# A change to a kernel

A Trainium2 kernel in Tile for eight cores. Each change is traced through the code before it is run; then its result is given, and at the end why.

## The inputs

From the reference program:

~~~python
D_MODEL = 1024
BATCH = 1
SEQ = 1024
DEPTH = 1
HEAD_DIM = 64
N_HEADS_DIL = 8
DIL_WIDTH = N_HEADS_DIL * HEAD_DIM
N_HEADS_DIFF = 4
DIFF_WIDTH = N_HEADS_DIFF * 2 * HEAD_DIM
MIX_WIDTH = DIL_WIDTH + DIFF_WIDTH
IN_WIDTH = 3 * MIX_WIDTH
DILATIONS = ((128, 1), (512, 4), (2048, 16))
BAND = 128
N_BUCKETS = 32
MAX_DISTANCE = 2048
N_BIAS_HEADS = N_HEADS_DIL + N_HEADS_DIFF
D_FF = -(-8 * D_MODEL // (3 * 256)) * 256
Q_BLOCK = 128
EPS = 1e-6
SUBLN_EPS = 1e-5
NEG = -1e30
kernel_name = "hybrid_dilated_diffattn_block"
_drawn_inputs = setup_float32
def setup_float32(seed: int = 0) -> dict:
    key = jax.random.key(0)
    ks = jax.random.split(key, 12)
    f32 = jnp.float32
    x = jax.random.normal(ks[0], (BATCH, SEQ, D_MODEL), f32)
    g_attn = 1.0 + 0.01 * jax.random.normal(ks[1], (DEPTH, D_MODEL), f32)
    w_in = jax.random.normal(ks[2], (DEPTH, D_MODEL, IN_WIDTH), f32) * D_MODEL ** -0.5
    w_out = jax.random.normal(ks[3], (DEPTH, MIX_WIDTH, D_MODEL), f32) * MIX_WIDTH ** -0.5
    rel_bias = 0.1 * jax.random.normal(ks[4], (N_BUCKETS, N_BIAS_HEADS), f32)
    lambda_qk = 0.1 * jax.random.normal(ks[5], (DEPTH, 4, HEAD_DIM), f32)
    subln_g = 1.0 + 0.01 * jax.random.normal(ks[6], (DEPTH, 2 * HEAD_DIM), f32)
    g_ffn = 1.0 + 0.01 * jax.random.normal(ks[7], (DEPTH, D_MODEL), f32)
    w_gate_up = jax.random.normal(ks[8], (DEPTH, D_MODEL, 2 * D_FF), f32) * D_MODEL ** -0.5
    w_down = jax.random.normal(ks[9], (DEPTH, D_FF, D_MODEL), f32) * D_FF ** -0.5
    g_final = 1.0 + 0.01 * jax.random.normal(ks[10], (D_MODEL,), f32)
    return {"x": x, "g_attn": g_attn, "w_in": w_in, "w_out": w_out,
            "rel_bias": rel_bias, "lambda_qk": lambda_qk, "subln_g": subln_g,
            "g_ffn": g_ffn, "w_gate_up": w_gate_up, "w_down": w_down,
            "g_final": g_final}
def setup_float32(seed=0):
    import zlib
    import numpy as np
    out = dict(_drawn_inputs(seed))
    spreads = {}
    factors = {'g_attn': 5.237, 'subln_g': 8.0, 'g_ffn': 8.0, 'g_final': 5.848}
    for name, (base, spread) in spreads.items():
        noise = np.random.default_rng([zlib.crc32(name.encode()), seed]).standard_normal(out[name].shape)
        drawn = base * np.exp(spread * noise) if base else spread * noise
        out[name] = __import__('jax').numpy.asarray(drawn.astype(out[name].dtype))
    for name, factor in factors.items():
        out[name] = (out[name] * factor).astype(out[name].dtype)
    return out
def setup_inputs():
    return {k: jnp.asarray(v).astype(jnp.bfloat16) for k, v in setup_float32(0).items()}
~~~

## The kernel

This version passes the check below. Parts that the changes do not touch are left out, as marked.

~~~python
import math
from contextlib import ExitStack
import numpy as np
import ml_dtypes
import concourse.bass as bass
from concourse import mybir
from concourse.kernels.custom_comms.mesh import (
    tile_mesh_allgather_device,
    tile_mesh_alltoall_device,
)
BF = mybir.dt.bfloat16
HF = mybir.dt.float16
F32 = mybir.dt.float32
ACT = mybir.ActivationFunctionType
ALU = mybir.AluOpType
AX = mybir.AxisListType
P = 128
D = 1024
S = 1024
DFF = 2816
NFT = DFF // P
NEG = -1e30
NEARLY = 9
NDN = 9
G8 = [list(range(8))]
LAM_INIT = 0.8 - 0.6 * math.exp(0.0)
def input_shard_spec():
    return {}
def _bucket(n):
    n = np.maximum(n, 0)
    nf = np.maximum(n, 1).astype(np.float32)
    large = 16 + (
        np.log(nf / np.float32(16)) / np.float32(math.log(2048 / 16)) * np.float32(16)
    ).astype(np.int32)
    return np.where(n < 16, n, np.minimum(large, 31))
def _onehot(dists, dil, lo, hi):
    m = np.asarray(dists)
    out = np.zeros((33, m.size), np.float32)
    ok = (m >= lo) & (m <= hi)
    b = _bucket(m * dil)
    for i in range(m.size):
        out[b[i] if ok[i] else 32, i] = 1.0
    return out
# ... lines 44 to 46 left out
SEGS = {}
NV = 2304
def _vectors():
    both = []
    for row, group in enumerate((
        (("T1", V1, 1, 128), ("B1", V1[::-1], 1, 128), ("T2", V1, 4, 128), ("B2", V1[::-1], 4, 128),
         ("T3", V3, 16, 128), ("B3", V3[::-1], 16, 128)),
        (("T4", V4, 1, 1 << 20), ("B4", V4[::-1], 1, 1 << 20)),
    )):
        off, parts = 0, []
        for name, d, dil, hi in group:
            SEGS[name] = row * NV + off
            off += d.size
            parts.append(_onehot(d, dil, 0, hi))
        parts.append(np.zeros((33, NV - off), np.float32))
        both.append(np.concatenate(parts, 1))
    return np.stack(both, 1).reshape(33, 2 * NV)
def _consts():
    ident = np.eye(P, dtype=np.float32)
    perm2 = np.zeros((P, 4, P), np.float32)
    mask2 = np.zeros((P, 2, 4, 4), np.float32)
    for l in range(P):
        for r in range(4):
            perm2[l, r, 4 * (l % 32) + r] = 1
        mask2[l, :, l // 32, :] = 1
    perm3 = np.zeros((P, 8, P), np.float32)
    mask3 = np.zeros((P, 8, 8), np.float32)
    for p in range(P):
        hi, l = p // 64, p % 64
        for r8 in range(8):
            perm3[p, r8, 16 * (l % 8) + 8 * hi + r8] = 1
        mask3[p, l // 8, :] = 1
    return np.concatenate(
        [ident, ident[::-1], np.kron(np.eye(2), np.eye(64)[::-1]), perm2.reshape(P, -1), perm3.reshape(P, -1), mask2.reshape(P, -1), mask3.reshape(P, -1)], 1
    )
def kernel(tc, ins, outs):
# ... lines 83 to 86 left out
    oh_d = nc.inline_tensor(oh_np.astype(ml_dtypes.bfloat16), name="onehot_c")
    cn_np = _consts().astype(ml_dtypes.bfloat16)
    cn_d = nc.inline_tensor(cn_np, name="const_c")
    NCN = cn_np.shape[1]
    pid = nc.partition_id()
    vec_d = nc.dram_tensor("vec_scratch", [2, NV], BF)
    v_d = nc.dram_tensor("v_scratch", [S, 64], HF)
    with (
        nc.allow_non_contiguous_dma(reason="small vectors"),
        tc.tile_pool(name="keep", bufs=1, side="left") as keep,
        tc.tile_pool(name="ps", bufs=2, space=bass.MemoryType.PSUM) as psp,
        ExitStack() as rstack_l,
    ):
        def ps(tag, shape, dt=F32, name="ps"):
            return psp.tile(shape, dt, tag="ps" + tag, name=name)
        def rstd_of(pool, ssq, n, eps, name, rb=1):
            t0 = pool.tile([P, ssq.shape[1]], F32, name=name + "a", tag=name + "a", bufs=rb)
            t1 = pool.tile([P, ssq.shape[1]], F32, name=name + "b", tag=name + "b", bufs=rb)
            nc.gpsimd.tensor_scalar(out=t0[:], in0=ssq, scalar1=1.0 / n, scalar2=eps, op0=ALU.mult, op1=ALU.add)
            nc.gpsimd.tensor_tensor(out=t1[:], in0=t0[:], in1=mhalf[:, 0 : ssq.shape[1]], op=ALU.pow)
            return t1
        wgu = [keep.tile([P, 8, 512], BF, name=f"wgu{c}") for c in range(NEARLY)]
        wo_dil = keep.tile([64, 8, D], BF, name="wo_dil")
        wo_dif = keep.tile([P, 4, D], BF, name="wo_dif")
        xo = keep.tile([P, D], BF, name="xo")
        gfin = keep.tile([P, D], BF, name="gfin")
        gffn = keep.tile([P, 8], BF, name="gffn")
        gsub = keep.tile([P, 1], BF, name="gsub")
        gsub8 = keep.tile([P, 1], F32, name="gsub8")
        lqk = keep.tile([P, 256], BF, name="lqk")
        nlam = keep.tile([P, 1], F32, name="nlam")
        cn = keep.tile([P, NCN], BF, name="cn")
        id16 = keep.tile([P, P], HF, name="id16")
# ... lines 120 to 123 left out
        perm2 = cn[:, o : o + 512].rearrange("p (r i) -> p r i", r=4)
        o += 512
        perm3 = cn[:, o : o + 1024].rearrange("p (r i) -> p r i", r=8)
        o += 1024
        mask2 = cn[:, o : o + 32]
        o += 32
        mask3 = cn[:, o : o + 64]
        mhalf = keep.tile([P, 4], F32, name="mhalf")
        nc.gpsimd.memset(mhalf[:], -0.5)
        wg = ins["w_gate_up"][0].rearrange("(k p) n -> p k n", p=P)
        def load_wgu(t, c, step=2):
            for gu in range(2):
                for k in range(0, 8, step):
                    nc.sync.dma_start(
                        out=t[:, k : k + step, gu * 256 : gu * 256 + 256],
                        in_=wg[:, k : k + step, gu * DFF + c * 256 : gu * DFF + (c + 1) * 256])
        rdif = keep.tile([P, 8, P], BF, name="rdif")
        rdil = keep.tile([64, 8, P], BF, name="rdil")
        rstack = ExitStack()
        att = rstack.enter_context(tc.tile_pool(name="att", bufs=1, side="right"))
        Qd = att.tile([65, S], HF, name="Qd")
        Kd = att.tile([65, S], HF, name="Kd")
        Qf = att.tile([65, S], HF, name="Qf")
        Kf = att.tile([65, S], HF, name="Kf")
        Vd = att.tile([P, 8, P], HF, name="Vd")
        Vf = att.tile([P, 8, 129], HF, name="Vf")
        V2 = att.tile([P, 4, 2, P], HF, name="V2")
        V3t = att.tile([P, 8, P], HF, name="V3t")
        TB12 = att.tile([P, 4, 256], BF, name="TB12")
        TB3 = att.tile([P, 2, 64], BF, name="TB3")
        T1 = TB12[:, 0]
        T2 = TB12[:, 2]
        T3 = TB3[:, 0]
        T4 = att.tile([P, S], BF, name="T4")
        B1 = att.tile([P, 256], BF, name="B1")
        B2 = att.tile([P, 256], BF, name="B2")
        B3 = att.tile([P, 64], BF, name="B3")
        B4 = att.tile([P, S], BF, name="B4")
        one16 = att.tile([1, 1], HF, name="one16")
        zz = att.tile([P, P], BF, name="zz")
        p3 = att.tile([P, 8, 2, 64], BF, name="p3")
        def junk():
            return att.tile([P, 512], F32, name="junk", tag="junk", bufs=2)
        mf = att.tile([P, 8], F32, name="mf")
        nmf = att.tile([P, 8], BF, name="nmf")
        m1 = att.tile([P, 8], F32, name="m1")
        m2 = att.tile([P, 2, 4], F32, name="m2")
        m3 = att.tile([P, 8], F32, name="m3")
# ... lines 172 to 176 left out
        def dif_max(qb, c0):
            n = (qb + 1) * P
            w = min(512, n - c0)
            s = ps("a", [P, 512], name="sf")
            nc.tensor.matmul(s[:, 0:w], lhsT=Qf[0:64, qb * P : (qb + 1) * P], rhs=Kf[0:64, c0 : c0 + w], start=True, stop=True)
            if c0 + w == n:
                acc = mf[:, qb : qb + 1]
            else:
                acc = att.tile([P, 1], F32, name="mpart", tag="mpart", bufs=4)[:]
            prev = mpart.pop(qb, -3.0e38)
            u0 = 896 - P * qb + c0
            nc.vector.tensor_tensor_reduce(
                out=junk()[:, 0:w], in0=s[:, 0:w], in1=B4[:, u0 : u0 + w], scale=1.0, scalar=prev,
                op0=ALU.add, op1=ALU.max, accum_out=acc)
            mpart[qb] = acc
        def dil_max1(qb):
            k0 = max(qb - 1, 0) * P
            w = (qb + 1) * P - k0
            s = ps("a", [P, 256], name="s1")
            nc.tensor.matmul(s[:, 0:w], lhsT=Qd[0:64, qb * P : (qb + 1) * P], rhs=Kd[0:64, k0 : k0 + w], start=True, stop=True)
            nc.vector.tensor_tensor_reduce(
                out=junk()[:, 0:w], in0=s[:, 0:w], in1=B1[:, 256 - w : 256], scale=1.0, scalar=-3.0e38,
                op0=ALU.add, op1=ALU.max, accum_out=m1[:, qb : qb + 1])
        def dil_max2(nb, r):
            w = P * (nb + 1)
            s = ps("a", [P, 256], name="s2")
            nc.tensor.matmul(s[:, 0:w], lhsT=Qs2[0:64, r, nb * P : nb * P + P], rhs=Ks2[0:64, r, 0:w], start=True, stop=True)
            nc.vector.tensor_tensor_reduce(
                out=junk()[:, 0:w], in0=s[:, 0:w], in1=B2[:, 256 - w : 256], scale=1.0, scalar=-3.0e38,
                op0=ALU.add, op1=ALU.max, accum_out=m2[:, nb, r : r + 1])
        def dil_max3():
            s3 = ps("a", [P, 8, 64], name="s3")
            for r in range(16):
                hh, r8 = r // 8, r % 8
                nc.tensor.matmul(s3[hh * 64 : hh * 64 + 64, r8, :], lhsT=Qs3[0:64, r, :], rhs=Ks3[0:64, r, :], start=True, stop=True)
            t3v = junk()[:].rearrange("p (a b) -> p a b", a=8)
            nc.vector.tensor_tensor(out=t3v, in0=s3[:], in1=B3[:].unsqueeze(1).to_broadcast([P, 8, 64]), op=ALU.add)
            nc.vector.tensor_reduce(out=m3[:], in_=t3v, axis=AX.X, op=ALU.max)
        def max_row(nm, Q, hf):
            pr = ps("d", [1, 512], name="prow")
            for b in range(4):
                nc.tensor.matmul(pr[:, b * P : (b + 1) * P], lhsT=nm[:, 4 * hf + b : 4 * hf + b + 1], rhs=ident, start=True, stop=True)
            nc.scalar.copy(Q[64:65, hf * 512 : hf * 512 + 512], pr[:])
        def dif_row(hf):
            nc.vector.tensor_scalar_mul(nmf[:, 4 * hf : 4 * hf + 4], mf[:, 4 * hf : 4 * hf + 4], -1.0)
            max_row(nmf, Qf, hf)
        PT = {}
        def dif_prob(hf, kb):
            q0 = max(P * kb, 512 * hf)
            w = 512 * hf + 512 - q0
            s = ps("b", [P, 512], name="stf")
            nc.tensor.matmul(s[:, 0:w], lhsT=flip, rhs=T4[:, q0 - P * kb : q0 - P * kb + w], start=True, stop=False)
            nc.tensor.matmul(s[:, 0:w], lhsT=Kf[:, kb * P : (kb + 1) * P], rhs=Qf[:, q0 : q0 + w], start=False, stop=True)
            pt = (phb if hf else att).tile([P, w], BF, name=f"pt{hf}_{kb}")
            nc.scalar.activation(pt[:], s[:, 0:w], ACT.Exp)
            PT[hf, kb] = (pt, q0)
        EA = {mybir.EngineType.PE, mybir.EngineType.DVE, mybir.EngineType.Activation, mybir.EngineType.SP, mybir.EngineType.Pool}
        EB = {mybir.EngineType.PE, mybir.EngineType.DVE, mybir.EngineType.Activation, mybir.EngineType.SP}
        with tc.tile_pool(name="pha", bufs=1, side="left") as pha, tc.manual_schedule(engines=EA):
            win = pha.tile([P, 8, 448], BF, name="win")
            wh = pha.tile([P, 8, 448], HF, name="wh")
            tab = pha.tile([33, 2, 2], BF, name="tab")
            oh = pha.tile([33, 2, NV], BF, name="oh")
            gat8 = pha.tile([8, P], BF, name="gat8")
            gat32 = pha.tile([P, 8], F32, name="gat32")
            xT = pha.tile([P, 8, S], HF, name="xT")
            xs = [pha.tile([P, D], BF, name=f"xt{t}") for t in range(8)]
            vec = pha.tile([2, NV], BF, name="vec")
            Bst = pha.tile([P, S], BF, name="Bst")
            wv = w_in[0].rearrange("(k p) n -> p k n", p=P)
            def load_x(t):
                nc.sync.dma_start(out=xs[t][:], in_=x[0, t * P : (t + 1) * P, :])
            def load_win(j, g):
                nc.sync.dma_start(out=win[:, :, j * 64 : (j + 1) * 64], in_=wv[:, :, bass.ds(pid * 64 + g * 512, 64)])
            def skew(row, name, *dims):
                return bass.AP(vec_d, SEGS[name], list(dims))
            nc.vector.memset(tab[:], 0.0)
            nc.vector.memset(tab[32:33, 0, 0:1], NEG)
            nc.vector.memset(tab[32:33, 1, 1:2], NEG)
            nc.scalar.dma_start(out=oh[:], in_=oh_d[:].rearrange("p (a n) -> p a n", a=2))
            nc.scalar.dma_start(out=cn[:, 0:384], in_=cn_d[:, 0:384])
            nc.scalar.dma_start(out=gat8[:], in_=ins["g_attn"][0].rearrange("(k p) -> k p", p=P))
            load_x(0)
            load_x(1)
            load_x(2)
            nc.sync.dma_start(out=tab[0:32, 0, 0:1], in_=ins["rel_bias"][:, bass.ds(pid, 1)])
            nc.sync.dma_start(out=tab[0:32, 1, 1:2], in_=ins["rel_bias"][:, bass.ds(pid // 2 + 8, 1)])
            load_x(3)
            load_win(2, 1)
            load_win(3, 4)
            load_win(0, 0)
            load_win(1, 3)
            for t in range(4, 8):
                load_x(t)
            load_win(4, 2)
            nc.sync.dma_start(out=win[:, :, 320:448], in_=wv[:, :, bass.ds((pid // 2) * P + 5 * 512, P)])
            for t_, v_ in ((Kd[64:65, :], 1.0), (Kf[64:65, :], 1.0), (Vf[:, :, 128:129], 1.0), (one16[:], 1.0)):
                nc.gpsimd.memset(t_, v_)
            def bias_vec(j, eng):
                c0, c1 = j * 512, min(j * 512 + 512, NV)
                pv = ps("d", [2, 512], name="pvec")
                for a in range(2):
                    nc.tensor.matmul(pv[:, 0 : c1 - c0], lhsT=tab[:, a], rhs=oh[:, a, c0:c1], start=(a == 0), stop=(a == 1))
                if eng == "v":
                    nc.vector.tensor_copy(vec[:, c0:c1], pv[:, 0 : c1 - c0])
                else:
                    nc.scalar.copy(vec[:, c0:c1], pv[:, 0 : c1 - c0])
            xh = {}
            def x_norm(t):
                ssq = pha.tile([P, 1], F32, name="ssq", tag="ssq", bufs=4)
                nc.scalar.activation(rdif[:].rearrange("p a b -> p (a b)"), xs[t][:], ACT.Square, accum_out=ssq[:])
                xh[t] = rstd_of(pha, ssq[:], D, 1e-6, "rx", 4)
            def x_scale(t):
                rst = xh[t]
                xh[t] = pha.tile([P, D], HF, name="xh", tag="xh", bufs=2)
                nc.vector.tensor_scalar_mul(xh[t][:], xs[t][:], rst[:])
            def x_turn(t):
                pt = ps("a", [P, 8, P], HF, name="pxt")
                for k in range(8):
                    nc.tensor.transpose(pt[:, k, :], xh[t][:, k * P : (k + 1) * P], id16[:])
                xh[t] = pt
            def x_out(t):
                nc.vector.tensor_copy(xT[:, :, t * P : (t + 1) * P], xh.pop(t)[:])
            pq_of = {}
            def proj(which, hf):
                cs = slice(hf * 512, hf * 512 + 512)
                pq = ps("b", [P, 512], name="pq")
                for k in range(8):
                    nc.tensor.matmul(pq[:], lhsT=wh[:, k, which * P : which * P + P], rhs=xT[:, k, cs], start=(k == 0), stop=(k == 7))
                pq_of[which, hf] = pq
            def proj_out(which, hf):
                td, tf = ((Qd, Qf), (Kd, Kf))[which]
                cs = slice(hf * 512, hf * 512 + 512)
                pq = pq_of.pop((which, hf))
                if which == 0:
                    nc.scalar.mul(tf[0:64, cs], pq[64:128, :], 0.125)
                    nc.scalar.mul(td[0:64, cs], pq[0:64, :], 0.125)
                else:
                    nc.scalar.copy(tf[0:64, cs], pq[64:128, :])
                    nc.scalar.copy(td[0:64, cs], pq[0:64, :])
            def fold(eng, c0, c1):
                for k in range(8):
                    if eng == "v":
                        nc.vector.tensor_scalar_mul(wh[:, k, c0:c1], win[:, k, c0:c1], gat32[:, k : k + 1])
                    else:
                        nc.scalar.mul(wh[:, k, c0:c1], win[:, k, c0:c1], gat32[:, k : k + 1])
            def vproj(b):
                pv = ps("c", [P, 192], name="pv")
                for k in range(8):
                    nc.tensor.matmul(pv[:], lhsT=xT[:, k, b * P : (b + 1) * P], rhs=wh[:, k, 256:448], start=(k == 0), stop=(k == 7))
                nc.scalar.copy(Vd[:, b, 0:64], pv[:, 0:64])
                nc.scalar.copy(Vf[:, b, 0:128], pv[:, 64:192])
            x_norm(0)
            nc.vector.tensor_copy(id16[:], ident)
            pga = ps("b", [P, 8], BF, name="pga")
            nc.tensor.transpose(pga[:], gat8[:], ident[0:8, 0:8])
            nc.vector.tensor_copy(gat32[:], pga[:])
            bias_vec(0, "a")
            bias_vec(1, "v")
            x_norm(1)
            x_scale(0)
            x_turn(0)
            x_norm(2)
            bias_vec(2, "a")
            x_scale(1)
            x_out(0)
            bias_vec(3, "v")
            x_turn(1)
            x_norm(3)
            bias_vec(4, "a")
            nc.scalar.dma_start(out=vec_d[:], in_=vec[:])
            x_scale(2)
            x_out(1)
            x_turn(2)
            x_norm(4)
            x_scale(3)
            x_out(2)
            x_turn(3)
            x_norm(5)
            nc.sync.dma_start(out=Bst[:], in_=skew(1, "B4", [1, P], [1, S]))
            nc.sync.dma_start(out=TB12[:], in_=skew(0, "T1", [1, P], [383, 4], [1, 256]))
            for hh in range(2):
                nc.sync.dma_start(out=TB3[hh * 64 : hh * 64 + 64], in_=skew(0, "T3", [1, 64], [127, 2], [1, 64]))
            nc.sync.dma_start(out=T4[:], in_=skew(1, "T4", [1, P], [1, S]))
            x_out(3)
            fold("v", 128, 256)
            proj(1, 0)
            x_norm(6)
            x_norm(7)
            fold("v", 0, 128)
            x_scale(4)
            x_turn(4)
            x_scale(5)
            x_out(4)
            x_turn(5)
            x_scale(6)
            x_out(5)
            proj(0, 0)
            proj_out(1, 0)
            x_turn(6)
            x_scale(7)
            x_out(6)
            x_turn(7)
            x_out(7)
            proj_out(0, 0)
            proj(1, 1)
            fold("v", 256, 448)
            for c0 in (0, 512):
                pb = ps("d", [P, 512], name="pb")
                nc.tensor.matmul(pb[:], lhsT=flip, rhs=Bst[:, c0 : c0 + 512], start=True, stop=True)
                nc.scalar.copy(B4[:, c0 : c0 + 512], pb[:])
            nc.sync.dma_start(out=cn[:, 384:NCN], in_=cn_d[:, 384:NCN])
            nc.sync.dma_start(out=lqk[:], in_=ins["lambda_qk"][0].flatten().partition_broadcast(P))
            nc.sync.dma_start(out=gsub[:], in_=ins["subln_g"][0].rearrange("(p o) -> p o", o=1))
            nc.sync.dma_start(out=xo[:], in_=x[0, bass.ds(pid * P, P), :])
            wod = w_out[0, 0:512, :].rearrange("(h p) n -> p h n", p=64)
            wof = w_out[0, 512:1024, :].rearrange("(h p) n -> p h n", p=P)
            for h in range(0, 4, 2):
                nc.sync.dma_start(out=wo_dif[:, h : h + 2], in_=wof[:, h : h + 2])
            for h in range(0, 8, 2):
                nc.sync.dma_start(out=wo_dil[:, h : h + 2], in_=wod[:, h : h + 2])
            nc.sync.dma_start(out=gffn[:], in_=ins["g_ffn"][0].rearrange("(k p) -> p k", p=P))
            nc.sync.dma_start(out=gfin[:], in_=ins["g_final"][:].partition_broadcast(P))
            for c in range(NEARLY):
                load_wgu(wgu[c], c, 4 if c < 4 else 2)
            proj_out(1, 1)
            proj(0, 1)
            dif_max(0, 0)
            dif_max(1, 0)
            proj_out(0, 1)
            pb = ps("d", [P, 512], name="pb")
            for j, tl in ((0, B1), (1, B2)):
                nc.tensor.matmul(pb[:, j * 256 : j * 256 + 256], lhsT=flip, rhs=TB12[:, 2 * j + 1], start=True, stop=True)
                nc.scalar.copy(tl[:], pb[:, j * 256 : j * 256 + 256])
            pb = ps("d", [P, 512], name="pb")
            nc.tensor.matmul(pb[:, 0:64], lhsT=flip64, rhs=TB3[:, 1], start=True, stop=True)
            nc.scalar.copy(B3[:], pb[:, 0:64])
            for t_, v_ in ((Vd[:, :, 64:128], 1.0), (V2[:, :, :, 64:128], 1.0), (V3t[:, :, 64:128], 1.0), (zz[:], 0.0),
                           (p3[0:64, :, 1, :], 0.0), (p3[64:128, :, 0, :], 0.0)):
                nc.gpsimd.memset(t_, v_)
            early = [(dif_max, 2, 0), (dif_max, 3, 0)] + [(dif_max, qb, c0) for qb in range(4, 8) for c0 in (0, 512)]
            after = {1: [(dif_row, 0)], 2: [(dif_prob, 0, 0)], 3: [(dif_prob, 0, 1)], 4: [(dif_prob, 0, 2)], 5: [(dif_row, 1), (dif_prob, 0, 3)]}
            dunits = [(dil_max1, b) for b in range(8)] + [(dil_max2, nb, r) for nb in range(2) for r in range(4)] + [(dil_max3,)]
            for b in range(8):
                vproj(b)
                for _ in range(2):
                    src = early if early else dunits
                    u = src.pop(0)
                    u[0](*u[1:])
                for u in after.get(b, ()):
                    u[0](*u[1:])
            nc.gpsimd.dma_start(out=v_d[:].rearrange("(b p) d -> p b d", p=P), in_=Vd[:, :, 0:64])
            for r in range(4):
                nc.gpsimd.dma_start(out=V2[:, r, :, 0:64], in_=v_d[:].rearrange("(nb l r) d -> r l nb d", nb=2, r=4)[r])
            for hh in range(2):
                nc.gpsimd.dma_start(
                    out=V3t[hh * 64 : hh * 64 + 64, :, 0:64],
                    in_=v_d[:].rearrange("(l hh r) d -> hh l r d", hh=2, r=8)[hh])
        phb = rstack.enter_context(tc.tile_pool(name="phb", bufs=1, side="right"))
        late = tc.tile_pool(name="late", bufs=1, side="left")
        late_pool = rstack_l.enter_context(late)
        wdn = [late_pool.tile([P, 2, D], BF, name=f"wdn{c}") for c in range(NDN)]
        wd = ins["w_down"][0].rearrange("(c t p) n -> c p t n", p=P, t=2)
        for c in range(NDN):
            for h in range(2):
                nc.sync.dma_start(out=wdn[c][:, :, h * 512 : h * 512 + 512], in_=wd[c][:, :, h * 512 : h * 512 + 512])
        sdif = phb.tile([P, 8, P], BF, name="sdif")
        def dif_val(qb):
            po = ps("c", [P, 129], name="pof")
            for kb in range(qb + 1):
                pt, q0 = PT[qb // 4, kb]
                nc.tensor.matmul(po[:], lhsT=pt[:, qb * P - q0 : qb * P - q0 + P], rhs=Vf[:, kb, :], start=(kb == 0), stop=(kb == qb))
            rc = phb.tile([P, 1], F32, name="rc", tag="rc", bufs=4)
            nc.vector.reciprocal(rc[:], po[:, 128:129])
            nc.vector.tensor_scalar_mul(sdif[:, qb, :], po[:, 0:128], rc[:])
        man = rstack.enter_context(tc.manual_schedule(engines=EB))
        for kb in range(8):
            dif_prob(1, kb)
            for _ in range(2):
                if dunits:
                    u = dunits.pop(0)
                    u[0](*u[1:])
            if kb % 2:
                dif_val(kb // 2)
        while dunits:
            u = dunits.pop(0)
            u[0](*u[1:])
        junkl = phb.tile([P, 64], F32, name="junkl")
        ls = phb.tile([P, 2], F32, name="ls")
        for j in range(2):
            nc.vector.tensor_tensor_reduce(
                out=junkl[:], in0=lqk[:, 128 * j : 128 * j + 64], in1=lqk[:, 128 * j + 64 : 128 * j + 128],
                scale=1.0, scalar=0.0, op0=ALU.mult, op1=ALU.add, accum_out=ls[:, j : j + 1],
            )
        le = phb.tile([P, 2], F32, name="le")
        nc.scalar.activation(le[:], ls[:], ACT.Exp)
        nc.vector.tensor_sub(nlam[:], le[:, 1:2], le[:, 0:1])
        nc.vector.tensor_scalar_add(nlam[:], nlam[:], -LAM_INIT)
        nc.vector.tensor_scalar_mul(gsub8[:], gsub[:], 1.0 - LAM_INIT)
        mx2 = phb.tile([P, 2, 4, 4], BF, name="mx2")
        mx3 = phb.tile([P, 8, 8], BF, name="mx3")
        nc.vector.tensor_tensor(out=mx2[:], in0=mask2.rearrange("p (a j r) -> p a j r", a=2, j=4), in1=m2[:].unsqueeze(2).to_broadcast([P, 2, 4, 4]), op=ALU.mult)
        nc.vector.tensor_tensor(out=mx3[:], in0=mask3.rearrange("p (b r) -> p b r", b=8), in1=m3[:].unsqueeze(1).to_broadcast([P, 8, 8]), op=ALU.mult)
        pn = ps("d", [P, 2, 8], name="pn")
        pn3 = ps("d", [P, 8], name="pn3")
        mx2v = mx2[:].rearrange("p a j r -> p (a j) r")
        for r in range(4):
            nc.tensor.matmul(pn[:, 0, :], lhsT=perm2[:, r, :], rhs=mx2v[:, :, r], start=(r == 0), stop=(r == 3))
        for r in range(8):
            nc.tensor.matmul(pn3[:], lhsT=perm3[:, r, :], rhs=mx3[:, :, r], start=(r == 0), stop=(r == 7))
        mm = phb.tile([P, 8], F32, name="mm")
        nmd = phb.tile([P, 8], BF, name="nmd")
        nc.vector.tensor_tensor(out=mm[:], in0=m1[:], in1=pn[:, 0, :], op=ALU.max)
        nc.vector.tensor_tensor(out=mm[:], in0=mm[:], in1=pn3[:], op=ALU.max)
        nc.vector.tensor_scalar_mul(nmd[:], mm[:], -1.0)
        for hf in range(2):
            max_row(nmd, Qd, hf)
        p1, p2a, p2b = [], [], []
        def dil_prob1(kp):
            s = ps("b", [P, 2, 256], name="st1")
            pt = phb.tile([P, 2, 256], BF, name=f"p1_{kp}")
            for j in range(2):
                kb = 2 * kp + j
                w = 256 if kb < 7 else 128
                nc.tensor.matmul(s[:, j, 0:w], lhsT=flip, rhs=T1[:, 0:w], start=True, stop=False)
                nc.tensor.matmul(s[:, j, 0:w], lhsT=Kd[:, kb * P : (kb + 1) * P], rhs=Qd[:, kb * P : kb * P + w], start=False, stop=True)
            if kp < 3:
                nc.scalar.activation(pt[:], s[:], ACT.Exp)
            else:
                sf = s[:].rearrange("p a b -> p (a b)")
                pf = pt[:].rearrange("p a b -> p (a b)")
                nc.scalar.activation(pf[:, 0:384], sf[:, 0:384], ACT.Exp)
            p1.append(pt)
        def dil_prob2(rp):
            s = ps("b", [P, 2, 256], name="st2")
            for j in range(2):
                r = 2 * rp + j
                nc.tensor.matmul(s[:, j, :], lhsT=flip, rhs=T2[:], start=True, stop=False)
                nc.tensor.matmul(s[:, j, :], lhsT=Ks2[:, r, 0:P], rhs=Qs2[:, r, :], start=False, stop=True)
            pt = phb.tile([P, 2, 256], BF, name=f"p2_{rp}")
            nc.scalar.activation(pt[:], s[:], ACT.Exp)
            p2a.append(pt)
        def dil_prob2b():
            s = ps("b", [P, 4, P], name="st2b")
            for r in range(4):
                nc.tensor.matmul(s[:, r, :], lhsT=flip, rhs=T2[:, 0:P], start=True, stop=False)
                nc.tensor.matmul(s[:, r, :], lhsT=Ks2[:, r, P:256], rhs=Qs2[:, r, P:256], start=False, stop=True)
            pt = phb.tile([P, 4, P], BF, name="p2b")
            nc.scalar.activation(pt[:], s[:], ACT.Exp)
            p2b.append(pt)
        def dil_prob3():
            s = ps("b", [P, 8, 64], name="st3")
            nc.tensor.matmul(s[:], lhsT=flip64, rhs=T3[:].unsqueeze(1).to_broadcast([P, 8, 64]), start=True, stop=False)
            for r in range(16):
                hh, r8 = r // 8, r % 8
                nc.tensor.matmul(s[hh * 64 : hh * 64 + 64, r8, :], lhsT=Ks3[:, r, :], rhs=Qs3[:, r, :], start=False, stop=(r8 == 7))
            nc.scalar.activation(p3[0:64, :, 0, :], s[0:64], ACT.Exp)
            nc.scalar.activation(p3[64:128, :, 1, :], s[64:128], ACT.Exp)
        units = [(dil_prob1, k) for k in range(4)] + [(dil_prob2, 0), (dil_prob2, 1), (dil_prob2b,), (dil_prob3,)]
        for qb in range(4, 8):
# ... lines 537 to 542 left out
        sdil = phb.tile([64, S], BF, name="sdil")
        pos = []
        for hf in range(2):
# ... lines 546 to 562 left out
        for hf in range(2):
            po = pos[hf]
            drow = phb.tile([1, 512], HF, name="drow", tag="drow", bufs=2)
# ... lines 566 to 569 left out
            rc4 = phb.tile([P, 4], HF, name="rc4", tag="rc4", bufs=2)
            rc4f = phb.tile([P, 4], F32, name="rc4f", tag="rc4f", bufs=2)
            nc.vector.reciprocal(rc4f[:], pd[:])
            nc.vector.tensor_copy(rc4[:], rc4f[:])
            osb = phb.tile([64, 512], F32, name="osb", tag="osb", bufs=2)
            nc.scalar.copy(osb[:], po[0:64, :])
            pb = ps("d", [64, 512], name="prb")
            for b in range(4):
                nc.tensor.matmul(pb[:, b * P : b * P + P], lhsT=rc4[:, b : b + 1].to_broadcast([P, 64]), rhs=id16[:], start=True, stop=True)
            nc.vector.tensor_tensor(out=sdil[:, hf * 512 : hf * 512 + 512], in0=osb[:], in1=pb[:], op=ALU.mult)
        tile_mesh_alltoall_device(tc, rdil[:], sdil[:].rearrange("p (s f) -> p s f", s=8), replica_groups=G8)
        rstack.close()
        with tc.tile_pool(name="phc", bufs=1, side="right") as phc:
            for c in range(NEARLY, 11):
                wgu.append(phc.tile([P, 8, 512], BF, name=f"wgu{c}"))
                load_wgu(wgu[c], c)
            for c in range(NDN, 11):
                wdn.append(phc.tile([P, 2, D], BF, name=f"wdn{c}"))
                for h in range(2):
                    nc.sync.dma_start(out=wdn[c][:, :, h * 512 : h * 512 + 512], in_=wd[c][:, :, h * 512 : h * 512 + 512])
            rv = rdif[:].rearrange("p (h c) d -> p h c d", c=2)
            cmb = phc.tile([P, 4, P], F32, name="cmb")
            nc.vector.scalar_tensor_tensor(out=cmb[:], in0=rv[:, :, 1, :], scalar=nlam[:], in1=rv[:, :, 0, :], op0=ALU.mult, op1=ALU.add)
            jk2 = phc.tile([P, D], BF, name="jk2")
            s4 = phc.tile([P, 4], F32, name="s4")
            for h in range(4):
                nc.scalar.activation(jk2[:, h * P : h * P + P], cmb[:, h, :], ACT.Square, accum_out=s4[:, h : h + 1])
            r4 = rstd_of(phc, s4[:], P, 1e-5, "r4")
            cb = jk2[:, 512:1024].rearrange("p (h d) -> p h d", h=4)
            for h in range(4):
                nc.vector.tensor_scalar_mul(cb[:, h, :], cmb[:, h, :], r4[:, h : h + 1])
            pm = ps("d", [P, 4, P], BF, name="pm")
            for h in range(4):
                nc.tensor.transpose(pm[:, h, :], cb[:, h, :], ident)
            mixT = phc.tile([P, 4, P], BF, name="mixT")
            nc.vector.tensor_scalar_mul(mixT[:], pm[:], gsub8[:])
            x1 = phc.tile([P, D], F32, name="x1")
            ss2 = phc.tile([P, 2], F32, name="ss2")
            pys = [ps("c", [P, 512], name=f"py{n}") for n in range(2)]
            for n in range(2):
                ns = slice(n * 512, n * 512 + 512)
                for h in range(4):
                    nc.tensor.matmul(pys[n][:], lhsT=mixT[:, h, :], rhs=wo_dif[:, h, ns], start=(h == 0), stop=False)
            for n in range(2):
                ns = slice(n * 512, n * 512 + 512)
# ... lines 615 to 618 left out
            st = phc.tile([P, 1], F32, name="st")
            nc.vector.tensor_tensor(out=st[:], in0=ss2[:, 0:1], in1=ss2[:, 1:2], op=ALU.add)
            rs = rstd_of(phc, st[:], D, 1e-6, "rs")
            hb = phc.tile([P, D], BF, name="hb")
            hT = phc.tile([P, 8, P], BF, name="hT")
# ... lines 624 to 631 left out
            for c in range(11):
# ... lines 633 to 636 left out
                sg = phc.tile([P, 2, P], F32, name="sg", tag="sg", bufs=3)
                nc.scalar.activation(sg[:], pg[:, 0:2, :], ACT.Silu)
                a = phc.tile([P, 2, P], BF, name=f"aT{c}")
# ... lines 640 to 642 left out
            sf2 = phc.tile([P, 2], F32, name="sf2")
# ... lines 644 to 650 left out
            st2 = phc.tile([P, 1], F32, name="st2")
# ... lines 652 to 655 left out
            ev = phc.tile([P, 8, D], BF, name="ev")
# ... lines 657 to 659 left out
~~~

## The check

Each version is built for the chip and then run in the instruction-level simulator with its race detector on. The run must end, and the outputs must be finite and agree with the reference within bounds. A version can fail by a data race, a semaphore race, a deadlock, NaN or inf, wrong values, a read of memory that it has not written, or a refusal by the build. The simulator fills memory that was never written with NaN and refuses most reads of bytes that still belong to an earlier tile. Tile gives a tile its slot at its first write; tiles of one tag take their slots in the order in which the code first writes them, while other ready work may be reordered; a deadlock over slots is found when the kernel is built.

## Change 1, to the kernel above

~~~diff
--- before.py
+++ after.py
@@ -21,7 +21,7 @@
 NFT = DFF // P
 NEG = -1e30
 NEARLY = 9
-NDN = 9
+NDN = 6
 G8 = [list(range(8))]
 LAM_INIT = 0.8 - 0.6 * math.exp(0.0)
 def input_shard_spec():
@@ -60,7 +60,7 @@
             parts.append(_onehot(d, dil, 0, hi))
         parts.append(np.zeros((33, NV - off), np.float32))
         both.append(np.concatenate(parts, 1))
-    return np.stack(both, 1).reshape(33, 2 * NV)
+    return np.concatenate([both[0], np.zeros((31, NV), np.float32), both[1]], 0)
 def _consts():
     ident = np.eye(P, dtype=np.float32)
     perm2 = np.zeros((P, 4, P), np.float32)
@@ -235,8 +235,8 @@
         with tc.tile_pool(name="pha", bufs=1, side="left") as pha, tc.manual_schedule(engines=EA):
             win = pha.tile([P, 8, 448], BF, name="win")
             wh = pha.tile([P, 8, 448], HF, name="wh")
-            tab = pha.tile([33, 2, 2], BF, name="tab")
-            oh = pha.tile([33, 2, NV], BF, name="oh")
+            tab = pha.tile([97, 2], BF, name="tab")
+            oh = pha.tile([97, NV], BF, name="oh")
             gat8 = pha.tile([8, P], BF, name="gat8")
             gat32 = pha.tile([P, 8], F32, name="gat32")
             xT = pha.tile([P, 8, S], HF, name="xT")
@@ -251,23 +251,23 @@
             def skew(row, name, *dims):
                 return bass.AP(vec_d, SEGS[name], list(dims))
             nc.vector.memset(tab[:], 0.0)
-            nc.vector.memset(tab[32:33, 0, 0:1], NEG)
-            nc.vector.memset(tab[32:33, 1, 1:2], NEG)
-            nc.scalar.dma_start(out=oh[:], in_=oh_d[:].rearrange("p (a n) -> p a n", a=2))
+            nc.vector.memset(tab[32:33, 0:1], NEG)
+            nc.vector.memset(tab[96:97, 1:2], NEG)
             nc.scalar.dma_start(out=cn[:, 0:384], in_=cn_d[:, 0:384])
-            nc.scalar.dma_start(out=gat8[:], in_=ins["g_attn"][0].rearrange("(k p) -> k p", p=P))
-            load_x(0)
-            load_x(1)
-            load_x(2)
-            nc.sync.dma_start(out=tab[0:32, 0, 0:1], in_=ins["rel_bias"][:, bass.ds(pid, 1)])
-            nc.sync.dma_start(out=tab[0:32, 1, 1:2], in_=ins["rel_bias"][:, bass.ds(pid // 2 + 8, 1)])
-            load_x(3)
+            nc.scalar.dma_start(out=oh[:], in_=oh_d[:])
+            nc.gpsimd.dma_start(out=tab[0:32, 0:1], in_=ins["rel_bias"][:, bass.ds(pid, 1)])
+            nc.gpsimd.dma_start(out=tab[64:96, 1:2], in_=ins["rel_bias"][:, bass.ds(pid // 2 + 8, 1)])
+            nc.gpsimd.dma_start(out=gat8[:], in_=ins["g_attn"][0].rearrange("(k p) -> k p", p=P))
+            for t in range(4):
+                load_x(t)
             load_win(2, 1)
             load_win(3, 4)
+            load_x(4)
+            load_x(5)
             load_win(0, 0)
             load_win(1, 3)
-            for t in range(4, 8):
-                load_x(t)
+            load_x(6)
+            load_x(7)
             load_win(4, 2)
             nc.sync.dma_start(out=win[:, :, 320:448], in_=wv[:, :, bass.ds((pid // 2) * P + 5 * 512, P)])
             for t_, v_ in ((Kd[64:65, :], 1.0), (Kf[64:65, :], 1.0), (Vf[:, :, 128:129], 1.0), (one16[:], 1.0)):
@@ -275,8 +275,7 @@
             def bias_vec(j, eng):
                 c0, c1 = j * 512, min(j * 512 + 512, NV)
                 pv = ps("d", [2, 512], name="pvec")
-                for a in range(2):
-                    nc.tensor.matmul(pv[:, 0 : c1 - c0], lhsT=tab[:, a], rhs=oh[:, a, c0:c1], start=(a == 0), stop=(a == 1))
+                nc.tensor.matmul(pv[:, 0 : c1 - c0], lhsT=tab[:], rhs=oh[:, c0:c1], start=True, stop=True)
                 if eng == "v":
                     nc.vector.tensor_copy(vec[:, c0:c1], pv[:, 0 : c1 - c0])
                 else:
@@ -320,65 +319,68 @@
                         nc.vector.tensor_scalar_mul(wh[:, k, c0:c1], win[:, k, c0:c1], gat32[:, k : k + 1])
                     else:
                         nc.scalar.mul(wh[:, k, c0:c1], win[:, k, c0:c1], gat32[:, k : k + 1])
-            def vproj(b):
-                pv = ps("c", [P, 192], name="pv")
-                for k in range(8):
+            pv_of = {}
+            def vproj(b, h):
+                if h == 0:
+                    pv_of[b] = ps("c", [P, 192], name="pv")
+                pv = pv_of[b]
+                for k in range(4 * h, 4 * h + 4):
                     nc.tensor.matmul(pv[:], lhsT=xT[:, k, b * P : (b + 1) * P], rhs=wh[:, k, 256:448], start=(k == 0), stop=(k == 7))
+                if h == 0:
+                    return
                 nc.scalar.copy(Vd[:, b, 0:64], pv[:, 0:64])
                 nc.scalar.copy(Vf[:, b, 0:128], pv[:, 64:192])
-            x_norm(0)
             nc.vector.tensor_copy(id16[:], ident)
+            for t in range(4):
+                x_norm(t)
+            bias_vec(0, "v")
+            x_scale(0)
+            x_turn(0)
+            bias_vec(1, "v")
+            x_scale(1)
+            x_out(0)
+            x_turn(1)
+            bias_vec(2, "a")
+            bias_vec(3, "a")
+            x_scale(2)
+            x_out(1)
+            x_turn(2)
+            bias_vec(4, "a")
+            nc.scalar.dma_start(out=vec_d[:], in_=vec[:])
+            x_scale(3)
+            x_out(2)
+            x_turn(3)
             pga = ps("b", [P, 8], BF, name="pga")
             nc.tensor.transpose(pga[:], gat8[:], ident[0:8, 0:8])
             nc.vector.tensor_copy(gat32[:], pga[:])
-            bias_vec(0, "a")
-            bias_vec(1, "v")
-            x_norm(1)
-            x_scale(0)
-            x_turn(0)
-            x_norm(2)
-            bias_vec(2, "a")
-            x_scale(1)
-            x_out(0)
-            bias_vec(3, "v")
-            x_turn(1)
-            x_norm(3)
-            bias_vec(4, "a")
-            nc.scalar.dma_start(out=vec_d[:], in_=vec[:])
-            x_scale(2)
-            x_out(1)
-            x_turn(2)
             x_norm(4)
-            x_scale(3)
-            x_out(2)
-            x_turn(3)
             x_norm(5)
-            nc.sync.dma_start(out=Bst[:], in_=skew(1, "B4", [1, P], [1, S]))
-            nc.sync.dma_start(out=TB12[:], in_=skew(0, "T1", [1, P], [383, 4], [1, 256]))
-            for hh in range(2):
-                nc.sync.dma_start(out=TB3[hh * 64 : hh * 64 + 64], in_=skew(0, "T3", [1, 64], [127, 2], [1, 64]))
-            nc.sync.dma_start(out=T4[:], in_=skew(1, "T4", [1, P], [1, S]))
+            fold("v", 128, 256)
             x_out(3)
-            fold("v", 128, 256)
             proj(1, 0)
             x_norm(6)
             x_norm(7)
-            fold("v", 0, 128)
             x_scale(4)
             x_turn(4)
+            fold("v", 0, 128)
             x_scale(5)
             x_out(4)
-            x_turn(5)
-            x_scale(6)
-            x_out(5)
             proj(0, 0)
             proj_out(1, 0)
+            x_turn(5)
+            x_out(5)
+            x_scale(6)
             x_turn(6)
             x_scale(7)
             x_out(6)
             x_turn(7)
             x_out(7)
             proj_out(0, 0)
+            nc.sync.dma_start(out=Bst[:], in_=skew(1, "B4", [1, P], [1, S]))
+            nc.sync.dma_start(out=TB12[:], in_=skew(0, "T1", [1, P], [383, 4], [1, 256]))
+            nc.sync.dma_start(out=T4[:], in_=skew(1, "T4", [1, P], [1, S]))
+            for hh in range(2):
+                nc.sync.dma_start(out=TB3[hh * 64 : hh * 64 + 64], in_=skew(0, "T3", [1, 64], [127, 2], [1, 64]))
             proj(1, 1)
             fold("v", 256, 448)
             for c0 in (0, 512):
@@ -401,6 +403,9 @@
                 load_wgu(wgu[c], c, 4 if c < 4 else 2)
             proj_out(1, 1)
             proj(0, 1)
+            for t_, v_ in ((Vd[:, :, 64:128], 1.0), (V2[:, :, :, 64:128], 1.0), (V3t[:, :, 64:128], 1.0), (zz[:], 0.0),
+                           (p3[0:64, :, 1, :], 0.0), (p3[64:128, :, 0, :], 0.0)):
+                nc.gpsimd.memset(t_, v_)
             dif_max(0, 0)
             dif_max(1, 0)
             proj_out(0, 1)
@@ -411,20 +416,17 @@
             pb = ps("d", [P, 512], name="pb")
             nc.tensor.matmul(pb[:, 0:64], lhsT=flip64, rhs=TB3[:, 1], start=True, stop=True)
             nc.scalar.copy(B3[:], pb[:, 0:64])
-            for t_, v_ in ((Vd[:, :, 64:128], 1.0), (V2[:, :, :, 64:128], 1.0), (V3t[:, :, 64:128], 1.0), (zz[:], 0.0),
-                           (p3[0:64, :, 1, :], 0.0), (p3[64:128, :, 0, :], 0.0)):
-                nc.gpsimd.memset(t_, v_)
-            early = [(dif_max, 2, 0), (dif_max, 3, 0)] + [(dif_max, qb, c0) for qb in range(4, 8) for c0 in (0, 512)]
-            after = {1: [(dif_row, 0)], 2: [(dif_prob, 0, 0)], 3: [(dif_prob, 0, 1)], 4: [(dif_prob, 0, 2)], 5: [(dif_row, 1), (dif_prob, 0, 3)]}
-            dunits = [(dil_max1, b) for b in range(8)] + [(dil_max2, nb, r) for nb in range(2) for r in range(4)] + [(dil_max3,)]
-            for b in range(8):
-                vproj(b)
-                for _ in range(2):
-                    src = early if early else dunits
-                    u = src.pop(0)
-                    u[0](*u[1:])
-                for u in after.get(b, ()):
-                    u[0](*u[1:])
+            units = [(dif_max, 2, 0), (dif_max, 3, 0)] + [(dif_max, qb, c0) for qb in range(4, 8) for c0 in (0, 512)]
+            units += [(dil_max1, b) for b in range(8)] + [(dil_max2, nb, r) for nb in range(2) for r in range(4)] + [(dil_max3,)]
+            V = [(vproj, b, h) for b in range(8) for h in range(2)]
+            fill = V[0:4] + [(dif_prob, 0, 0)] + V[4:6] + [(dif_prob, 0, 1)] + V[6:8] + [(dif_prob, 0, 2)] + V[8:10] + [(dif_prob, 0, 3)] + V[10:16]
+            rows = {1: 0, 9: 1}
+            for i in range(len(fill)):
+                u = units.pop(0)
+                u[0](*u[1:])
+                fill[i][0](*fill[i][1:])
+                if i in rows:
+                    dif_row(rows[i])
             nc.gpsimd.dma_start(out=v_d[:].rearrange("(b p) d -> p b d", p=P), in_=Vd[:, :, 0:64])
             for r in range(4):
                 nc.gpsimd.dma_start(out=V2[:, r, :, 0:64], in_=v_d[:].rearrange("(nb l r) d -> r l nb d", nb=2, r=4)[r])
@@ -435,6 +437,9 @@
         phb = rstack.enter_context(tc.tile_pool(name="phb", bufs=1, side="right"))
         late = tc.tile_pool(name="late", bufs=1, side="left")
         late_pool = rstack_l.enter_context(late)
+        for c in range(NEARLY, 11):
+            wgu.append(late_pool.tile([P, 8, 512], BF, name=f"wgu{c}"))
+            load_wgu(wgu[c], c)
         wdn = [late_pool.tile([P, 2, D], BF, name=f"wdn{c}") for c in range(NDN)]
         wd = ins["w_down"][0].rearrange("(c t p) n -> c p t n", p=P, t=2)
         for c in range(NDN):
@@ -450,17 +455,34 @@
             nc.vector.reciprocal(rc[:], po[:, 128:129])
             nc.vector.tensor_scalar_mul(sdif[:, qb, :], po[:, 0:128], rc[:])
         man = rstack.enter_context(tc.manual_schedule(engines=EB))
-        for kb in range(8):
-            dif_prob(1, kb)
-            for _ in range(2):
-                if dunits:
-                    u = dunits.pop(0)
+        fill = [(dif_prob, 1, kb) for kb in range(8)]
+        while units or fill:
+            for q in (units, fill):
+                if q:
+                    u = q.pop(0)
                     u[0](*u[1:])
-            if kb % 2:
-                dif_val(kb // 2)
-        while dunits:
-            u = dunits.pop(0)
-            u[0](*u[1:])
+        mx2 = phb.tile([P, 2, 4, 4], BF, name="mx2")
+        mx3 = phb.tile([P, 8, 8], BF, name="mx3")
+        nc.vector.tensor_tensor(out=mx2[:], in0=mask2.rearrange("p (a j r) -> p a j r", a=2, j=4), in1=m2[:].unsqueeze(2).to_broadcast([P, 2, 4, 4]), op=ALU.mult)
+        nc.vector.tensor_tensor(out=mx3[:], in0=mask3.rearrange("p (b r) -> p b r", b=8), in1=m3[:].unsqueeze(1).to_broadcast([P, 8, 8]), op=ALU.mult)
+        pn = ps("d", [P, 2, 8], name="pn")
+        pn3 = ps("d", [P, 8], name="pn3")
+        mx2v = mx2[:].rearrange("p a j r -> p (a j) r")
+        dif_val(0)
+        dif_val(1)
+        for r in range(4):
+            nc.tensor.matmul(pn[:, 0, :], lhsT=perm2[:, r, :], rhs=mx2v[:, :, r], start=(r == 0), stop=(r == 3))
+        for r in range(8):
+            nc.tensor.matmul(pn3[:], lhsT=perm3[:, r, :], rhs=mx3[:, :, r], start=(r == 0), stop=(r == 7))
+        mm = phb.tile([P, 8], F32, name="mm")
+        nmd = phb.tile([P, 8], BF, name="nmd")
+        nc.vector.tensor_tensor(out=mm[:], in0=m1[:], in1=pn[:, 0, :], op=ALU.max)
+        nc.vector.tensor_tensor(out=mm[:], in0=mm[:], in1=pn3[:], op=ALU.max)
+        nc.vector.tensor_scalar_mul(nmd[:], mm[:], -1.0)
+        dif_val(2)
+        dif_val(3)
+        for hf in range(2):
+            max_row(nmd, Qd, hf)
         junkl = phb.tile([P, 64], F32, name="junkl")
         ls = phb.tile([P, 2], F32, name="ls")
         for j in range(2):
@@ -473,24 +495,6 @@
         nc.vector.tensor_sub(nlam[:], le[:, 1:2], le[:, 0:1])
         nc.vector.tensor_scalar_add(nlam[:], nlam[:], -LAM_INIT)
         nc.vector.tensor_scalar_mul(gsub8[:], gsub[:], 1.0 - LAM_INIT)
-        mx2 = phb.tile([P, 2, 4, 4], BF, name="mx2")
-        mx3 = phb.tile([P, 8, 8], BF, name="mx3")
-        nc.vector.tensor_tensor(out=mx2[:], in0=mask2.rearrange("p (a j r) -> p a j r", a=2, j=4), in1=m2[:].unsqueeze(2).to_broadcast([P, 2, 4, 4]), op=ALU.mult)
-        nc.vector.tensor_tensor(out=mx3[:], in0=mask3.rearrange("p (b r) -> p b r", b=8), in1=m3[:].unsqueeze(1).to_broadcast([P, 8, 8]), op=ALU.mult)
-        pn = ps("d", [P, 2, 8], name="pn")
-        pn3 = ps("d", [P, 8], name="pn3")
-        mx2v = mx2[:].rearrange("p a j r -> p (a j) r")
-        for r in range(4):
-            nc.tensor.matmul(pn[:, 0, :], lhsT=perm2[:, r, :], rhs=mx2v[:, :, r], start=(r == 0), stop=(r == 3))
-        for r in range(8):
-            nc.tensor.matmul(pn3[:], lhsT=perm3[:, r, :], rhs=mx3[:, :, r], start=(r == 0), stop=(r == 7))
-        mm = phb.tile([P, 8], F32, name="mm")
-        nmd = phb.tile([P, 8], BF, name="nmd")
-        nc.vector.tensor_tensor(out=mm[:], in0=m1[:], in1=pn[:, 0, :], op=ALU.max)
-        nc.vector.tensor_tensor(out=mm[:], in0=mm[:], in1=pn3[:], op=ALU.max)
-        nc.vector.tensor_scalar_mul(nmd[:], mm[:], -1.0)
-        for hf in range(2):
-            max_row(nmd, Qd, hf)
         p1, p2a, p2b = [], [], []
         def dil_prob1(kp):
             s = ps("b", [P, 2, 256], name="st1")
@@ -580,28 +584,25 @@
         tile_mesh_alltoall_device(tc, rdil[:], sdil[:].rearrange("p (s f) -> p s f", s=8), replica_groups=G8)
         rstack.close()
         with tc.tile_pool(name="phc", bufs=1, side="right") as phc:
-            for c in range(NEARLY, 11):
-                wgu.append(phc.tile([P, 8, 512], BF, name=f"wgu{c}"))
-                load_wgu(wgu[c], c)
             for c in range(NDN, 11):
                 wdn.append(phc.tile([P, 2, D], BF, name=f"wdn{c}"))
                 for h in range(2):
                     nc.sync.dma_start(out=wdn[c][:, :, h * 512 : h * 512 + 512], in_=wd[c][:, :, h * 512 : h * 512 + 512])
             rv = rdif[:].rearrange("p (h c) d -> p h c d", c=2)
-            cmb = phc.tile([P, 4, P], F32, name="cmb")
+            cmb = late_pool.tile([P, 4, P], F32, name="cmb")
             nc.vector.scalar_tensor_tensor(out=cmb[:], in0=rv[:, :, 1, :], scalar=nlam[:], in1=rv[:, :, 0, :], op0=ALU.mult, op1=ALU.add)
-            jk2 = phc.tile([P, D], BF, name="jk2")
-            s4 = phc.tile([P, 4], F32, name="s4")
+            jk2 = late_pool.tile([P, D], BF, name="jk2")
+            s4 = late_pool.tile([P, 4], F32, name="s4")
             for h in range(4):
                 nc.scalar.activation(jk2[:, h * P : h * P + P], cmb[:, h, :], ACT.Square, accum_out=s4[:, h : h + 1])
-            r4 = rstd_of(phc, s4[:], P, 1e-5, "r4")
+            r4 = rstd_of(late_pool, s4[:], P, 1e-5, "r4")
             cb = jk2[:, 512:1024].rearrange("p (h d) -> p h d", h=4)
             for h in range(4):
                 nc.vector.tensor_scalar_mul(cb[:, h, :], cmb[:, h, :], r4[:, h : h + 1])
             pm = ps("d", [P, 4, P], BF, name="pm")
             for h in range(4):
                 nc.tensor.transpose(pm[:, h, :], cb[:, h, :], ident)
-            mixT = phc.tile([P, 4, P], BF, name="mixT")
+            mixT = late_pool.tile([P, 4, P], BF, name="mixT")
             nc.vector.tensor_scalar_mul(mixT[:], pm[:], gsub8[:])
             x1 = phc.tile([P, D], F32, name="x1")
             ss2 = phc.tile([P, 2], F32, name="ss2")
~~~

### Trace

1. The diff in order, no judgement.
 - `NDN` 9 to 6: tiles `wdn`.
 - `_vectors` returns 97 rows by NV instead of 33 by 2*NV; `tab` is [97, 2], `oh` [97, NV]; memsets at partitions 32 and 96.
 - Bias and `gat8` loads move to the gpsimd queue; `load_x` and `load_win` are reordered.
 - `bias_vec` uses one matmul, tag `psd`.
 - `vproj` splits in two halves, tag `psc`.
 - The norm/scale/turn/out sequence is reordered (tags `ssq`, `rxa`, `rxb`, `xh`, `psa`, `psb`); skew loads move later.
 - Pool memsets move earlier; `early`/`after`/`dunits` become `units`/`fill`/`rows`.
 - `wgu9`, `wgu10` move to `late_pool`; the `mx2` to `max_row` block moves before `junkl`, with `dif_val` between.
 - `cmb`, `jk2`, `s4`, `r4a`, `r4b`, `mixT` move to `late_pool`.

2. Bias table. `np.concatenate([both[0], zeros(31), both[1]], 0)` has 33+31+33 = 97 rows, so group 1 starts at row 64 and its mask row is 96. `tab[:]` is zeroed over all 97 rows, then `tab[32:33, 0:1]` and `tab[96:97, 1:2]` get NEG, and DMAs fill 0:32 of column 0 and 64:96 of column 1. Column 0 is zero on rows 33 to 96, so `pv[0]` sees only group 0; column 1 is zero on rows 0 to 63. Rows 33 to 63 of `oh` are loaded zeros. The contraction is 97, within 128. `SEGS` still gives `row * NV + off`, matching `vec` [2, NV]. The values equal those of the two-step sum.

3. Does the last bias slice fit? j = 4 gives c0 = 2048, c1 = 2304, 256 columns of a 512-column fp32 bank. Yes. The code that makes `oh_np` is left out; `oh_d[:]` is loaded whole, and the function returns 97 x 2304.

4. Gpsimd DMAs: `tab` was written first by the vector memsets, and Tile orders the DMA behind that write. `gat8` is an ordinary small load. Pool is in `EA`, so its program order is kept; the later `rstd_of` on Pool needs only `ssq` and `mhalf`. There is no cycle through these DMAs.

5. Slots of the norm sequence. `x_norm(0..3)` takes four of four `rxb` slots; `x_norm(4)` and `(5)` come after `x_scale(3)`, and 6 and 7 follow, so each slot's reader `x_scale(t-4)` is already earlier on the vector queue. `xh` has two: `x_scale(2)` needs `x_turn(0)`, earlier in the code; `x_scale(5)` needs `x_turn(3)`; `x_scale(7)` needs `x_turn(5)`. `psa` has two: `x_turn(2)` needs `x_out(0)`, `x_turn(5)` needs `x_out(3)`, `x_turn(7)` needs `x_out(5)`. All precede.

6. `psb` order: `pga`, pq(1,0), pq(0,0), pq(1,1), pq(0,1). pq(0,0) needs the `gat32` copy; pq(1,1) needs `proj_out(1, 0)`; pq(0,1) needs `proj_out(0, 0)`. Each is earlier. `fold("v", 128, 256)` follows the `gat32` copy and precedes `proj(1, 0)`; `fold("v", 0, 128)` precedes `proj(0, 0)`; `x_out(3)` precedes the first projection.

7. `psd`: pvec 0 to 4 rotate over two banks. pvec 4 needs the scalar copy of pvec 2, issued before it. Scalar first runs four Squares, which need only loads, so nothing waits in a circle. Reading `vec_d` later on sync still follows the scalar DMA that writes it; moving it later removes no producer.

8. The unit loop. `units` has 2+8+8+8+1 = 27 entries, `fill` 16+4 = 20. At i = 1 units (2,0) and (3,0) are done, with 0 and 1 before, so `dif_row(0)` has `mf[:, 0:4]`. `dif_prob(0,0)` is i = 4, after it. At i = 9 ten units are done, so `mf` 4 to 7 exist for `dif_row(1)`. At i = 19 the last `vproj(7, 1)` runs; seven units remain: (0,2), (0,3), (1,0..3) and `dil_max3`.

9. Split `vproj`: half 0 uses k 0..3 with start at 0, half 1 k 4..7 with stop at 7, in the same `pv_of[b]`. The matmuls between go to `psa`, another bank, so the written bits of this group are not cleared: the Trainium skill's PSUM page limits that clearing to one bank. `Vd` is evacuated after half 1, and `v_d` is stored after the loop.

10. The second loop drains seven units against eight `dif_prob(1, kb)`; `units` is then rebound later with nothing lost. `m2`, `m3` and `m1` are complete before `mx2`, `mx3`, `mm`. `pn` and `pn3` take both `psd` banks; `max_row` follows the two `mm` reads, so its banks come free. `dif_val(0..3)` needs PT of hf 0 and `Vf`, both made earlier.

11. Space, bytes per partition, small tiles padded to 32. keep: wgu 73728, wo 24576, xo and gfin 4096, lqk 512, cn 4032, id16 256, rdif and rdil 4096, small 160 = 111456. att: 33248. phb from printed lines: 24896. pha after the change: 67776 − 4608 = 63168; with keep and att 207872, under the 212992 that the Trainium skill's SBUF page gives (about 208 KiB).

12. late while att and phb are open: wgu 16384 + wdn 24576 = 40960. 111456+33248+24896+40960 = 210560, 2432 free. Left-out lines may add to phb.

13. Do `cmb` (2048), `jk2` (2048), `mixT` (1024) and four-column tiles (96) raise that to 215776, which is about 2,900 too many? They would if the pool reserves its final size throughout. But they are requested and first written after `rstack.close()`, when att and phb are gone, and a tile gets its slot at first write. With the right side free, 111456+46176 leaves about 55,200 for phc, whose printed tiles include five wdn of 4096 (20480), ev 16384, x1 4096, hb and hT 4096, sg 3072 and aT 5632: 53760 before small and unseen ones. That is close, with about 1,400 left, and printed lines do not exceed it.

14. Data in late tiles: `wgu` is appended 9 then 10, so index order holds; `wdn` 6..10 follows. `cmb` reads `rdif` and `nlam`, unchanged.

15. Weighing: values, slots and orders close. The riskiest new access is `cmb` and `jk2` growing in `late_pool`, closed by `rstack.close()` standing before their first write. The remaining doubt is a space refusal, from the narrow sums in steps 12 and 13. The forecast is a pass, with a build refusal as the main alternative.

Verdict before the run: it passes the check (chance of passing: 64 in 100).

### Result

The version was refused by the build.

~~~text
ValueError: Not enough space for pool "late" with 45.09375 kb per partition, max_allocated=0 in MemoryType.SB. There was 42.21875 kb per partition left
Pool allocated at kernel.py:499
~~~

## Trying a fix

Step 13 named this refusal but dismissed it: pool "late" reserves its final size while `att` and `phb` are open, whenever its tiles are first written. Of the message's two sizes, the 45.09375 kb requested is 46176 bytes: wgu9 and wgu10 16384, six `wdn` 24576, `cmb` 2048, `jk2` 2048, `mixT` 1024, and `s4`, `r4a`, `r4b` 96. The 42.21875 kb left is 43232 bytes, 160 below the printed sum, likely from left-out lines. The move of `cmb` to `mixT` set it off, on top of `wgu9`, `wgu10` and six `wdn`. A repair in `late` alone must take at least 2944 bytes out of it. `NDN = 5` takes 4096 and keeps the early `wgu` tiles and `cmb` to `mixT` there; moving those tiles back would undo more of the change.

~~~diff
--- before.py
+++ after.py
@@ -22,5 +22,5 @@
 NEG = -1e30
 NEARLY = 9
-NDN = 6
+NDN = 5
 G8 = [list(range(8))]
 LAM_INIT = 0.8 - 0.6 * math.exp(0.0)
~~~

`late` falls to 42080 bytes against 43232 left, so 1152 remain. `wdn5` moves to `phc` through the existing `range(NDN, 11)` loop, and the list order stays. The sum of `keep`, `late` and `phc` equals that of the passing kernel, because the same tiles are only divided differently; `phc` should fit. The remaining risk is a fault in the reordered sequences that the space refusal hid; the traced slots and producers close, so a pass is likely. Chance of passing: 85 in 100.

The patched version passed the check.

The run confirms that `NDN = 5` lets `late` fit, that `phc` still has room, and that the reordered sequences pass; it was not run on a chip. The patch cures the fault. It gives up the early place of `wdn5`: that tile now comes from `phc`, so its load is issued after `rstack.close()`. The 160 bytes laid to left-out lines remain a guess, marked as likely.

## Why change 1 failed

The build reserves a pool as one block of its full size, counted over the slots of all the tiles the code takes from it. That rule rests on the size in the message agreeing with the tile sum. In the passing kernel `late` held only nine `wdn` tiles, 36864 bytes, and the tiles from `cmb` to `mixT` came from `phc`, opened after `rstack.close()`.

On a chip. The build refuses this version, so no program exists and nothing reaches a chip.

The trace in hindsight. Step 13 went wrong. It formed a sum over the limit and named the condition, "if the pool reserves its final size throughout", then dismissed it because the tiles "are requested and first written after `rstack.close()`". It assumed that a tile getting its slot at first write also lets the pool grow then. A slot lies inside a pool; the extent of the pool is a separate matter. Its 215776 was the figure to compare with the about 208 KiB of step 11.

Step 12's 2432 free left out the six tiles that move to `late_pool` later, so it settled nothing about `late`. Step 15 repeated the error by calling `rstack.close()` the line that closes the riskiest access.

To carry over. When a change moves tiles into a pool opened earlier, add the slots of every tile that pool will ever hold (tiles of one tag share their `bufs` slots) and compare the total with the space left while the other pools open at that point are still live, whenever the tiles are first written.
